# A change to a kernel

A Trainium2 kernel in raw Bass. Each change is traced through the code before it is run; then its result is given, and at the end why.

## The inputs

From the reference program:

~~~python
D_MODEL = 1024
BATCH = 1
SEQ = 512
DEPTH = 2
DEC_BATCH = 8
DEC_SEQ = 8
PAST_LEN = 2048
PAGE_SIZE = 128
N_EVEN = (DEPTH + 1) // 2
N_ODD = DEPTH // 2
ALPHA = (2 * DEPTH) ** 0.25
BETA = (8 * DEPTH) ** -0.25
LN_EPS = 1e-5
RMS_EPS = 1e-6
F32 = jnp.float32
A_WIDTH = D_MODEL // 2
POOL_WINDOWS = (2, 4, 8, 16)
A_GROUPS = len(POOL_WINDOWS)
A_GROUP_DIM = A_WIDTH // A_GROUPS
POOL_BUF = max(POOL_WINDOWS) - 1
B_WIDTH = D_MODEL // 2
B_HEADS = 4
B_HEAD_DIM = B_WIDTH // B_HEADS
CHUNK = 128
EVEN_IN = A_WIDTH + 2 * B_WIDTH
C_WIDTH = D_MODEL // 2
C_HEAD_DIM = 64
C_HEADS = C_WIDTH // C_HEAD_DIM
C_DECAY_LORA = 64
C_ICLR_LORA = 64
C_GATE_LORA = 128
C_COLS = 3 * C_WIDTH + C_DECAY_LORA + C_ICLR_LORA + C_GATE_LORA
RWKV_GN_EPS = 64e-5
D_HEADS = 8
D_NOPE = 64
D_ROPE = 32
D_VDIM = 64
Q_LORA = 256
KV_LORA = 128
D_WIDTH = D_HEADS * D_VDIM
D_COLS = Q_LORA + KV_LORA + D_ROPE
ODD_IN = C_COLS + D_COLS
MLA_SCALE = (D_NOPE + D_ROPE) ** -0.5
ROPE_BASE = 10000.0
~~~

The reference program's inputs, by name, type and shape:

~~~text
x_prompt: float32 [1, 512, 1024]
x_sample: float32 [8, 8, 1024]
state_pool_buf: float32 [1, 8, 15, 512]
state_rwkv: float32 [1, 8, 8, 64, 64]
state_shift: float32 [1, 8, 1, 1792]
cache_ckv: float32 [1, 160, 128, 128]
cache_kpe: float32 [1, 160, 128, 32]
page_table: int32 [8, 16]
ln_g: float32 [2, 2, 1024]
ln_b: float32 [2, 2, 1024]
w_in_even: float32 [1, 1024, 1536]
pool_w: float32 [1, 4, 128, 128]
pool_scale: float32 [1, 512]
sgu_ln_g: float32 [1, 512]
sgu_ln_b: float32 [1, 512]
sgu_w: float32 [1, 4, 128, 128]
sgu_b: float32 [1, 4, 128]
w_out_even: float32 [1, 1024, 1024]
w_in_odd: float32 [1, 1024, 2208]
rwkv_mu: float32 [1, 1792]
rwkv_w0: float32 [1, 512]
rwkv_w2: float32 [1, 64, 512]
rwkv_a0: float32 [1, 512]
rwkv_a2: float32 [1, 64, 512]
rwkv_g2: float32 [1, 128, 512]
rwkv_kk: float32 [1, 512]
rwkv_ka: float32 [1, 512]
rwkv_rk: float32 [1, 512]
rwkv_gn_g: float32 [1, 512]
rwkv_gn_b: float32 [1, 512]
mla_gq: float32 [1, 256]
mla_gkv: float32 [1, 128]
mla_wuq: float32 [1, 256, 768]
mla_wuk: float32 [1, 8, 128, 64]
mla_wuv: float32 [1, 8, 128, 64]
w_out_odd: float32 [1, 1024, 1024]
w_router: float32 [1024, 16]
router_bias: float32 [16]
w_gate: float32 [2, 16, 1024, 256]
w_up: float32 [2, 16, 1024, 256]
w_down: float32 [2, 16, 256, 1024]
~~~

## The kernel

This version passes the check below. Parts that the changes do not touch are left out, as marked.

~~~python
from contextlib import ExitStack
import numpy as np
import concourse.bass as bass
from concourse import mybir
ALU = mybir.AluOpType
ACT = mybir.ActivationFunctionType
AX = mybir.AxisListType
F32 = mybir.dt.float32
P = 128
D_MODEL = 1024
KC = D_MODEL // P
SEQ = 512
DEC_B, DEC_T = 8, 8
NS = DEC_B * DEC_T
T = SEQ + NS
ROWS = [P] * (SEQ // P) + [NS]
NT = len(ROWS)
SPLITS = [(0, SEQ), (SEQ, NS)]
# ... lines 19 to 29 left out
Q_LORA, KV_LORA, D_ROPE, D_NOPE = 256, 128, 32, 64
# ... lines 31 to 34 left out
PAST = 2048
PAGE = 128
NPG = PAST // PAGE
N_EXP, EPG, NG = 16, 4, 4
D_EXP = 256
# ... lines 40 to 42 left out
NBANK = 8
BIG = 1e30
SLOT = 2048
NSLOT = 5
def constant_table():
    cols = {}
    parts = []
    at = 0
    def put(name, a):
        nonlocal at
        full = np.zeros((P, a.shape[1]), np.float32)
        full[:a.shape[0]] = a
        cols[name] = (at, a.shape[1])
        at += a.shape[1]
        parts.append(full)
    i = np.arange(P)[:, None]
    t = np.arange(P)[None, :]
    chunk = i // CH == t // CH
    sub = i // SUB == t // SUB
    put("ident", np.eye(P))
    put("lane", i % D_ROPE * 1.0)
    put("mNd", sub & (i < t))
    put("mNo", chunk & ~sub & (i < t))
    put("mG2", chunk & (i < t))
    put("mG3", -1.0 * (chunk & (i <= t)))
    put("mG4", chunk & (i <= t))
    put("mMd", sub & (i > t))
# ... lines 70 to 75 stand in the diff
    put("sNd", same & (i < t))
    put("sG3", -1.0 * (same & (i <= t)))
    put("sG4", same & (i <= t))
    put("sMd", same & (i > t))
    put("scum", np.concatenate([same & (i <= t), same & (i < t)], 1))
    put("ofbatch", i // DEC_T == np.arange(DEC_B)[None, :])
    q = np.arange(NS)[:, None] % DEC_T
    b, k = np.arange(DEC_B)[None, :, None], np.arange(NS)[None, None, :]
    seen = (k // DEC_T == b) & (k % DEC_T <= q[:, :, None])
    put("negS", np.where(seen, 0.0, -BIG).reshape(NS, -1))
    corr = np.ones((P, HB, 16))
    for g, w in enumerate(WINDOWS):
        corr[:, g] = (w / np.minimum(w, np.arange(16) + 1.0))[None]
    put("corr", corr.reshape(P, -1))
    put("iota", np.tile(np.arange(N_EXP) - float(N_EXP), (P, 1)))
    put("headof", (np.arange(P)[:, None] // HD == np.arange(P)[None, :] // HD) * 1.0)
    pos = np.concatenate([np.arange(SEQ), PAST + np.tile(np.arange(DEC_T), DEC_B)]).astype(np.float32)
    half = D_ROPE // 2
# ... lines 94 to 103 left out
CONST, CCOL = constant_table()
LAYERS = 2
JOBS = {}
N_JOBS = 0
def reserve(name, n=1):
    global N_JOBS
    JOBS[name] = (N_JOBS, n)
    N_JOBS += n
# ... lines 112 to 116 left out
for layer in range(LAYERS):
    L = f"{layer}."
# ... lines 119 to 123 left out
    else:
# ... lines 125 to 143 left out
        for u in range(N_ATT + LAG):
            if u < N_ATT:
                if u % 4 == 0:
                    reserve(f"q{u // 4}", 4)
                reserve(f"S{u}")
            if u >= LAG:
                reserve(f"PT{u - LAG}")
                reserve(f"O{u - LAG}")
                if (u - LAG) % 4 == 3:
                    reserve(f"yd{(u - LAG) // 4}")
        for b in range(DEC_B + 1):
            if b < DEC_B:
                reserve(f"Sb{b}", 5)
            if b > 0:
                reserve(f"PTb{b - 1}", 3)
                reserve(f"Ob{b - 1}")
        reserve("ydS")
# ... lines 161 to 175 stand in the diff
    BLOCKS.append((key, last_job))
for n in range(6):
    block(("ein", n), job("au", 4 * n + 3) if n < 4 else job("v", NT - 1))
for layer in range(LAYERS):
    if layer == 1:
        for n in range(9):
            block(("oin", n), job("c", 4 * n + 3) if n < 7 else job("dtok", NT - 1))
        for n in range(NSLOT):
            block(("scratch", n), job("ydS"))
# ... lines 185 to 192 stand in the diff
def columns(spec):
    at, out = 0, {}
    for name, n in spec:
        out[name] = (at, n)
        at += n
    return out, at
# ... lines 199 to 203 left out
def pack(spec, width, parts):
    out = np.zeros((P, width), np.float32)
    for name, a in parts.items():
        at, n = spec[name]
        out[:a.shape[0], at:at + n] = np.asarray(a).reshape(a.shape[0], n)
    return out
def lay_out(i):
    f = lambda name: np.asarray(i[name])
    rep = lambda a: np.broadcast_to(a.reshape(1, -1), (P, a.size))
    colsof = lambda a: a.reshape(-1, P).T
    def chunks(w):
        return w.reshape(-1, P, w.shape[1]).transpose(1, 0, 2)
    stream = np.zeros((len(LOADED), P, SLOT), np.float32)
    for r, n in enumerate(LOADED):
        kind, *rest = BLOCKS[n][0]
        if kind in ("ein", "oin"):
            w = chunks(f("w_in_even" if kind == "ein" else "w_in_odd")[0][:, 256 * rest[0]:256 * rest[0] + 256])
            stream[r].reshape(P, KC, 256)[:, :, 0:w.shape[2]] = w
# ... lines 222 to 227 stand in the diff
    xp = f("x_prompt")[0]
    x = np.zeros((P, NT, D_MODEL), np.float32)
    x[:, 0:4] = xp.reshape(4, P, D_MODEL).transpose(1, 0, 2)
    x[0:NS, 4] = xs
    xT = np.concatenate([xp, xs]).T.reshape(KC, P, T).transpose(1, 0, 2).reshape(P, -1)
# ... lines 233 to 236 left out
    for b in range(DEC_B):
        q = slice(DEC_T * b, DEC_T * b + DEC_T)
# ... lines 239 to 243 left out
    buf = f("state_pool_buf")[0].reshape(DEC_B, POOL_BUF, HB, P).transpose(3, 2, 0, 1).reshape(P, -1)
# ... lines 245 to 273 left out
def lay_back(o):
# ... lines 275 to 283 left out
    return (prompt(o["x"]), sample(o["x"]), pool_p, pool_s, o["sgu"].reshape(1, DEC_B, DEC_T, 512), st_p, st_s,
            sh[0:1].reshape(1, 1, 1, C_COLS), sh[1:].reshape(1, DEC_B, 1, C_COLS),
            prompt(o["ckv"])[None], sample(o["ckv"])[None], prompt(o["kpe"])[None], sample(o["kpe"])[None])
def program(nc, A, outs, upto=99):
    ctx = ExitStack()
    with ctx:
        def sb(name, cols, rows=P):
            return ctx.enter_context(nc.sbuf_tensor(name, [rows, cols], F32))
        def sem(name):
            return ctx.enter_context(nc.semaphore(name))
        banks = [ctx.enter_context(nc.psum_tensor(f"bank{b}", [P, 512], F32)) for b in range(NBANK)]
        const = sb("const", CONST.shape[1])
        x_t = sb("x", NT * D_MODEL)
        acc_t = sb("acc", NT * D_MODEL)
        xT_t = sb("xT", KC * T)
        cat_t = sb("cat", KC * T)
        ring = sb("ring", NSLOT * SLOT)
# ... lines 301 to 307 stand in the diff
            v = t[:, at:at + n]
            names = "abcd"[:len(shape)]
            if len(shape) > 1:
                v = v.rearrange(f"p ({' '.join(names)}) -> p {' '.join(names)}", **dict(zip(names, shape)))
            return v
        x = view(x_t, 0, NT, D_MODEL)
        acc = view(acc_t, 0, NT, D_MODEL)
        xT = view(xT_t, 0, KC, T)
        cat = view(cat_t, 0, KC, T)
        def c(name, rows=P):
            at, n = CCOL[name]
            return const[0:rows, at:at + n]
        def slot(n, *shape):
            return view(ring, (n % NSLOT) * SLOT, *shape)
        ident = c("ident")
# ... lines 323 to 326 left out
        filled = [sem(f"filled{b}") for b in range(NBANK)]
        emptied = [sem(f"emptied{b}") for b in range(NBANK)]
        slot_loaded = [sem(f"slot_loaded{s}") for s in range(NSLOT)]
# ... lines 330 to 345 left out
        ln_scaled = sem("ln_scaled")
        ln_done = sem("ln_done")
        stored = sem("stored")
        pooled_ready = sem("pooled_ready")
        vn_var = sem("vn_var")
# ... lines 351 to 356 stand in the diff
        kpe_rows = sem("kpe_rows")
        mla_loaded = sem("mla_loaded")
        page_loaded = [sem(f"page_loaded{i}") for i in range(2)]
        kpe_loaded = [sem(f"kpe_loaded{i}") for i in range(2)]
        pc_begun = sem("pc_begun")
# ... lines 362 to 384 left out
        def bank(n, *shape):
            b = banks[n % NBANK]
            if not shape:
                return b[:, :]
            m = int(np.prod(shape))
            names = "abcd"[:len(shape)]
            v = b[:, 0:m]
            if len(shape) > 1:
                v = v.rearrange(f"p ({' '.join(names)}) -> p {' '.join(names)}", **dict(zip(names, shape)))
            return v
        def claim(pe, n):
            if n >= NBANK:
                pe.wait_ge(emptied[n % NBANK], n // NBANK)
        def done(ins, n):
            ins.then_inc(filled[n % NBANK], 1)
        def take(eng, n):
            eng.wait_ge(filled[n % NBANK], n // NBANK + 1)
        def give(ins, n):
            ins.then_inc(emptied[n % NBANK], 1)
        def landed(eng, first, count):
            for n in range(max(first, first + count - NBANK), first + count):
# ... lines 406 to 411 stand in the diff
            pe.wait_ge(slot_loaded[n % NSLOT], 16 * loads)
            return n
        def stepper(eng, s):
            count = [0]
            def step(ins):
                count[0] += 1
                ins.then_inc(s, 1)
                eng.wait_ge(s, count[0])
            return step
        uT = view(work, 0, HB, T)
        aP = view(work, 2304, HB, 16 + SEQ)
        aS = view(work, 2304 + 2112, HB, DEC_B, POOL_BUF + DEC_T)
        o = 2304 + 2112 + 736
        vn = view(work, o, NT, A_W)
        o += NT * A_W
        sumP = view(work, o, 2, 16 + SEQ)
        o += 2 * (16 + SEQ)
        sumS = view(work, o, 2, DEC_B, POOL_BUF + DEC_T)
        o += 2 * DEC_B * (POOL_BUF + DEC_T)
        even = work[:, o:o + EV_W]
        even_at = o
        o += EV_W
        vstat = view(work, o, NT, HB, 6)
        o += NT * HB * 6
        vmv = view(work, o, NT, HB, 2)
        o += NT * HB * 2
        vrstd = view(work, o, NT, HB)
        o += NT * HB
        assert o <= WORK, o
        def ev(name, *shape):
            return view(work, even_at + EV[name][0], *shape)
        poolw, pscale = ev("poolw", HB, P), ev("pscale", HB)
        WT, WTs = ev("sguT", HB, P), ev("sguTs", HB, NS)
        sbias, sbiasS = ev("sbias", HB, P), ev("sbiasS", HB, NS)
# ... lines 446 to 472 stand in the diff
        stateS = view(work, o, 4, DEC_B, HD)
        o += 4 * DEC_B * HD
        stateP = view(work, o, 4, HD)
        o += 4 * HD
        cqT = view(work, o, 2, T)
        o += 2 * T
        ckvT = view(work, o, T)
        o += T
        kpeT = view(work, o, T)
        o += T
        ckv = view(work, o, NT, KV_LORA)
        o += NT * KV_LORA
        xs_at = o
        xs = view(work, o, CT, T)
        o += CT * T
        assert o <= WORK, o
# ... lines 489 to 557 left out
        assert 2 * SW + 2 * (NPG + 1) * NS + 2048 <= NSLOT * SLOT
        table = ctx.enter_context(nc.sbuf_tensor("table", [1, DEC_B * NPG], mybir.dt.int32))
        kpe_row = ctx.enter_context(nc.sbuf_tensor("kpe_row", [P, 4 * DEC_B], mybir.dt.int32))
        def mla(name, *shape):
            return view(work, ml_at + ML[name][0], *shape)
        wuqn, wuqp, wuqs = mla("wuqn", 2, NH, D_NOPE), mla("wuqp", 2, 2, P), mla("wuqs", 2, 2, P)
        wukT, wuv = mla("wukT", NH, KV_LORA), mla("wuv", NH, HD)
        def tok(tile):
            return slice(P * tile, P * tile + ROWS[tile])
        def store(eng, dst, src):
            n_stores[0] += 1
            eng.dma_start(dst, src).then_inc(stored, 16)
        block = ctx.enter_context(nc.Block())
# ... lines 571 to 577 stand in the diff
                    sp.dma_start(x_t[:, :], A["x"]).then_inc(x_loaded, 16)
                if key[0] == "wout" and key[1:] == (1, 0):
                    sp.wait_ge(table_loaded, 32)
                    landed_all(sp, f"yT{NT - 1}")
                    for b in range(DEC_B):
                        ids = [sp.value_load(table[0:1, b * NPG + i:b * NPG + i + 1], min_val=0,
                                             max_val=A["pages"].shape[0] - 1) for i in range(NPG)]
                        if b >= 2:
                            landed(sp, job(f"Ob{b - 2}"), 1)
                        dst = (xT_t if b % 2 == 0 else acc_t)[:, 0:2 * PGW].rearrange("p (w n) -> p w n", w=2)
# ... lines 588 to 603 stand in the diff
            store(pool, outs["pool_p"].rearrange("p (g r) -> p g r", g=HB), aP[:, :, 16 + SEQ - POOL_BUF:])
            pool.wait_ge(buf_in_place, 1)
            store(pool, outs["pool_s"].rearrange("p (g b r) -> p g b r", g=HB, b=DEC_B), aS[:, :, :, DEC_T:])
            pool.wait_ge(vn_ready, NT)
            store(pool, outs["sgu"], vn[0:NS, NT - 1, :])
            landed_all(pool, "0.out")
            pool.dma_start(wr, A["wr"].rearrange("p (c e) -> p c e", c=KC)).then_inc(router_loaded, 16)
# ... lines 611 to 616 stand in the diff
            pool.dma_start(work[:, rw_at:rw_at + RW_W], A["rwkv"]).then_inc(rwkv_loaded, 16)
            pool.dma_start(stateS, A["state"].rearrange("p (j b v) -> p j b v", j=4, b=DEC_B)).then_inc(state_loaded, 16)
            pool.wait_ge(xs_ready, CT)
            store(pool, outs["shift"].rearrange("p (c n) -> p c n", c=CT), shout)
            pool.wait_ge(mla_rows, 1)
            store(pool, outs["ckv"].rearrange("p (n c) -> p n c", n=NT), ckv)
            store(pool, outs["kpe"].rearrange("p (n c) -> p n c", n=NT), kp4[:, :, 0, :])
            landed_all(pool, f"yT{NT - 1}")
            pool.dma_start(work[:, ml_at:ml_at + ML_W], A["mla"]).then_inc(mla_loaded, 16)
# ... lines 626 to 629 left out
            for b in range(DEC_B):
                if b >= 2:
                    landed(pool, job(f"Ob{b - 2}"), 1)
                for i in range(4):
                    pool.indirect_dma_start(
                        out=kr[b % 2][:, P * i:P * i + P], out_offset=None,
                        in_=A["pages_kpe"].rearrange("g r n -> (g r) n"),
# ... lines 637 to 642 stand in the diff
        @block.tensor
        def _(pe):
            def transpose_x(name, norm):
                for tile in range(NT):
                    r = ROWS[tile]
                    if norm:
                        pe.wait_ge(ln_done, NT * (norm - 1) + tile + 1)
                    for g in range(2):
                        n = job(name, 2 * tile + g)
                        claim(pe, n)
                        for k in range(4):
                            i = pe.transpose(bank(n, 4, P)[:, k, 0:r], x[0:r, tile, P * (4 * g + k):P * (4 * g + k + 1)],
                                             ident[0:r, 0:r])
                        done(i, n)
            def out_projection(layer, name):
                for half in range(2):
                    w = [weights(pe, ("wout", layer, 2 * half + q)) for q in range(2)]
                    for tile in range(NT):
                        n = job(name, NT * half + tile)
                        claim(pe, n)
                        for q in range(2):
                            for k in range(KC):
                                i = pe.matmul(bank(n)[0:ROWS[tile], 256 * q:256 * q + 256], cat[:, k, tok(tile)],
                                              slot(w[q], KC, 256)[:, k, :], start=(k == 0), stop=(k == KC - 1))
                        done(i, n)
            def mixture(layer):
                L = f"{layer}."
                transpose_x(L + "mT", 2 * layer + 1)
                landed_all(pe, L + "mT")
                pe.wait_ge(router_loaded, 32)
                n = job(L + "router")
                claim(pe, n)
                for tile in range(NT):
                    for k in range(KC):
# ... lines 677 to 691 stand in the diff
                    landed(pe, job(f"{L}e{e}"), 8)
                    for half in range(2):
                        for tile in range(NT):
                            n = job(f"{L}e{e}", 8 + NT * half + tile)
                            claim(pe, n)
                            for k in range(2):
                                i = pe.matmul(bank(n)[0:ROWS[tile], :], hT[:, e % 2, k, tok(tile)],
                                              slot(w, 2, D_MODEL)[:, k, 512 * half:512 * half + 512],
                                              start=(k == 0), stop=(k == 1))
                            done(i, n)
            pe.wait_ge(xT_loaded, 16)
            for m in range(8):
                w = weights(pe, ("ein", m // 2))
                for s, (a, nn) in enumerate(SPLITS):
                    n = job("au", 2 * m + s)
                    claim(pe, n)
                    for k in range(KC):
# ... lines 709 to 741 left out
            def odd():
# ... lines 743 to 800 left out
                for tile in range(NT):
                    r = ROWS[tile]
                    tri = c("cum") if r == P else c("scum", r)
# ... lines 804 to 935 left out
            def latent_attention():
# ... lines 937 to 1016 left out
                def batch_values(b):
                    pe.wait_ge(snorm_s, b + 1)
                    for g in range(3):
                        n = job(f"PTb{b}", g)
                        claim(pe, n)
                        for k in range(8 if g < 2 else 1):
                            at = P * (8 * g + k)
# ... lines 1024 to 1054 left out
        def _(act):
            step = stepper(act, act_step)
            def copy_xT(name):
                for tile in range(NT):
                    n = job(name, 2 * tile)
                    take(act, n)
                    give(act.copy(xT[:, 0:4, tok(tile)], bank(n, 4, P)[:, :, 0:ROWS[tile]]), n)
            def norm(k):
# ... lines 1063 to 1065 left out
                for tile in range(NT):
                    r = ROWS[tile]
                    act.activation(x[0:r, tile, :], acc[0:r, tile, :], ACT.Identity, bias=nmr[0:r, tile:tile + 1],
                                   scale=rstd[0:r, tile:tile + 1]).then_inc(ln_scaled, 1)
            def mixture(layer):
                L = f"{layer}."
                copy_xT(L + "mT")
                n = job(L + "router")
# ... lines 1074 to 1085 stand in the diff
                    n = job("au", 2 * m + s)
                    take(act, n)
                    give(act.activation(uT[:, m - 4, a:a + nn], bank(n)[:, 0:nn], ACT.Gelu), n)
            for tile in range(NT):
                n = job("v", tile)
                take(act, n)
                give(act.activation(vn[0:ROWS[tile], tile, :], bank(n)[0:ROWS[tile], :], ACT.Gelu), n)
            act.wait_ge(even_loaded, 16)
            for g in range(HB):
                for s, (a, nn) in enumerate(SPLITS):
# ... lines 1096 to 1245 left out
        def _(dve):
# ... lines 1247 to 1252 left out
            def norm(k):
# ... lines 1254 to 1262 left out
                dve.tensor_scalar(rstd, mv[:, :, 1], LN_EPS, None, ALU.add).then_inc(ln_var, 1)
# ... lines 1264 to 1267 left out
                for tile in range(NT):
# ... lines 1269 to 1271 left out
                    dve.tensor_tensor(x[0:r, tile, :], x[0:r, tile, :], lnp[0:r, D_MODEL:], ALU.add).then_inc(ln_done, 1)
            def residual(name):
                for half in range(2):
                    for tile in range(NT):
# ... lines 1276 to 1278 left out
                        cols = slice(512 * half, 512 * half + 512)
# ... lines 1280 to 1289 left out
            def route(layer):
                n = job(f"{layer}.router")
                landed(dve, n, 1)
                dve.wait_ge(router_loaded, 32)
                step(dve.tensor_tensor(biased, score, rbias.unsqueeze(1).broadcast_to([P, NT, N_EXP]), ALU.add))
                b4 = biased.rearrange("p t (g e) -> p t g e", g=NG)
                first = True
                for i in range(EPG):
                    for j in range(i + 1, EPG):
                        step(dve.tensor_tensor(gs if first else gt, b4[:, :, :, i], b4[:, :, :, j], ALU.add))
                        if not first:
                            step(dve.tensor_tensor(gs, gs, gt, ALU.max))
                        first = False
                first_of(gm, gs, NG)
                gmb = gm.unsqueeze(3).broadcast_to([P, NT, NG, EPG])
                v4 = lambda a: a.rearrange("p t (g e) -> p t g e", g=NG)
                step(dve.tensor_scalar(gt, gm, BIG, -BIG, ALU.mult, ALU.add))
                step(dve.tensor_tensor(v4(t0), v4(biased), gmb, ALU.mult))
                step(dve.tensor_tensor(v4(t0), v4(t0), gt.unsqueeze(3).broadcast_to([P, NT, NG, EPG]), ALU.add))
# ... lines 1309 to 1321 stand in the diff
                for tile in range(NT):
                    r = ROWS[tile]
# ... lines 1324 to 1350 stand in the diff
            dve.wait_ge(even_loaded, 16)
            step(dve.tensor_tensor(WT, WT, c("triu").unsqueeze(1).broadcast_to([P, HB, P]), ALU.mult))
            dve.tensor_tensor(WTs[0:NS], WTs[0:NS], c("triu", NS)[:, 0:NS].unsqueeze(1).broadcast_to([NS, HB, NS]),
                              ALU.mult).then_inc(mask_applied, 1)
            dve.wait_ge(buf_loaded, 16)
# ... lines 1356 to 1366 left out
            landed(dve, job("au"), 8)
# ... lines 1368 to 1401 left out
            dve.tensor_scalar(vrstd, vmv[:, :, :, 1], LN_EPS, None, ALU.add).then_inc(vn_var, 1)
            dve.wait_ge(vn_std, 1)
            step(dve.reciprocal(vrstd, vrstd))
            for tile in range(NT):
# ... lines 1406 to 1411 left out
                dve.tensor_tensor(vn[0:r, tile, :], vn[0:r, tile, :], sgb[0:r, :], ALU.add).then_inc(vn_ready, 1)
# ... lines 1413 to 1427 left out
            def odd():
# ... lines 1429 to 1472 left out
                half = D_ROPE // 2
# ... lines 1474 to 1524 left out
                for tile in range(NT):
                    r = ROWS[tile]
                    for q in range(2):
# ... lines 1528 to 1530 left out
                        at = (slice(None), slice(2 * q, 2 * q + 2), tok(tile))
# ... lines 1532 to 1548 left out
            def recurrence(tile):
# ... lines 1550 to 1558 left out
                for step_name in (STEPS if prompt else STEPS_S):
                    for s in range(2):
# ... lines 1561 to 1575 left out
                        elif step_name in ("X1", "X2", "X3", "Z", "TT"):
# ... lines 1577 to 1579 left out
                            else:
                                before = {"X2": "X1", "X3": "X2", "Z": "X3", "TT": "Z"}[step_name]
# ... lines 1582 to 1638 left out
                dve.tensor_scalar(grs[0:r], gmv[0:r, :, 1], GN_EPS, None, ALU.add).then_inc(gn_var, 1)
# ... lines 1640 to 1651 left out
            def latent_attention():
# ... lines 1653 to 1669 left out
                dve.sem_inc(qpe_ready, 1) if False else dve.memset(rinv[:, 0:1], 0.0).then_inc(qpe_ready, 1)
# ... lines 1671 to 1696 left out
                def batch_peak(b):
                    row = sS[0:NS, b % 2, :]
# ... lines 1699 to 1709 left out
                for b in range(DEC_B):
# ... lines 1711 to 1713 left out
                    row = sS[0:NS, b % 2, :]
                    dve.tensor_scalar(row, row, rinv[0:NS, 2:3], None, ALU.mult).then_inc(snorm_s, 1)
# ... lines 1716 to 1737 left out
~~~

## The check

Each version is built for the chip and then run in the instruction-level simulator with its race detector on. The run must end, and the outputs must be finite and agree with the reference within bounds. A version can fail by a data race, a semaphore race, a deadlock, NaN or inf, wrong values, a read of memory that it has not written, or a refusal by the build. The simulator fills memory that was never written with NaN and refuses most reads of bytes that still belong to an earlier tile. The race detector takes semaphore waits and drains, with what follows from them, as order. Queue order serves between TensorE's matmuls and transposes, except in the row-tile case below; on another engine it does not order a compute instruction's write after an earlier compute instruction's read, whatever the distance. It also counts as data races, when nothing orders them, two engines on one PSUM bank and 32-partition quadrant, reads included; two matmuls from different row tiles of one tiling mode into one bank and quadrant; and two Pool instructions in which different Q7 cores both read or both write the same 16 partitions, the cores being counted from each operand's start partition. A wait on an engine's compute instruction covers its earlier compute instructions. Most reads of SBUF or PSUM bytes last written under another tensor's name are refused, padding included.

## Change 1, to the kernel above

~~~diff
--- before.py
+++ after.py
@@ -70,6 +70,9 @@
     put("cum", np.concatenate([chunk & (i <= t), chunk & (i < t)], 1))
     put("triu", i <= t)
     put("negtri", np.where(t <= i, 0.0, -BIG))
+    put("before", i < t)
+    put("ones", np.ones((P, P)))
+    put("rowbase", np.tile(P * np.arange(N_EXP) * 1.0, (P, 1)))
     i = np.arange(NS)[:, None]
     t = np.arange(NS)[None, :]
     same = i // DEC_T == t // DEC_T
@@ -161,15 +164,27 @@
     reserve(L + "out", 2 * NT)
     reserve(L + "mT", 2 * NT)
     reserve(L + "router")
+    reserve(L + "pos")
     for e in range(N_EXP):
         reserve(f"{L}e{e}", 8 + 2 * NT)
 def job(name, i=0):
     first, n = JOBS[name]
     assert 0 <= i < n, (name, i)
     return first + i
+SPARSE = ["T0", "T1", "GU", "HT", "D0", "D1"]
+SPARSE_ORDER = {}
+for kind in ("T0", "T1"):
+    SPARSE_ORDER[0, kind] = len(SPARSE_ORDER)
+for e in range(N_EXP + 1):
+    for at, kind in ((e + 1, "T0"), (e + 1, "T1"), (e - 1, "HT"), (e, "GU"), (e - 1, "D0"), (e - 1, "D1")):
+        if 0 <= at < N_EXP:
+            SPARSE_ORDER[at, kind] = len(SPARSE_ORDER)
+def sparse_job(layer, e, kind):
+    return job(f"{layer}.e0") + SPARSE_ORDER[e, kind]
 def unit_job(tile, step, parity):
     return job(f"unit{tile}", 2 * (STEPS if tile < NT - 1 else STEPS_S).index(step) + parity)
 BLOCKS = []
+FIRST_EXPERT_BLOCK = []
 BLOCK_AT = {}
 def block(key, last_job):
     BLOCK_AT[key] = len(BLOCKS)
@@ -185,8 +200,10 @@
     for n in range(4):
         block(("wout", layer, n), job(f"{layer}.out", NT * (n // 2) + NT - 1))
     for e in range(N_EXP):
-        block(("w_gate", layer, e), job(f"{layer}.e{e}", 6))
-        block(("w_up", layer, e), job(f"{layer}.e{e}", 7))
+        if e == 0:
+            FIRST_EXPERT_BLOCK.append(len(BLOCKS))
+        for q in range(2):
+            block(("w_gu", layer, e, q), job(f"{layer}.e{e}", 7))
         block(("w_down", layer, e), job(f"{layer}.e{e}", 7 + 2 * NT))
 LOADED = [n for n, (key, _) in enumerate(BLOCKS) if key[0] != "scratch"]
 ROW_AT = {n: i for i, n in enumerate(LOADED)}
@@ -222,6 +239,9 @@
         elif kind == "wout":
             w = f("w_out_even" if rest[0] == 0 else "w_out_odd")[0]
             stream[r] = chunks(w[:, 256 * rest[1]:256 * rest[1] + 256]).reshape(P, SLOT)
+        elif kind == "w_gu":
+            both = [chunks(f(k)[rest[0], rest[1]])[:, 4 * rest[2]:4 * rest[2] + 4] for k in ("w_gate", "w_up")]
+            stream[r] = np.concatenate(both, 2).reshape(P, SLOT)
         else:
             stream[r] = chunks(f(kind)[rest[0], rest[1]]).reshape(P, SLOT)
     xs = f("x_sample").reshape(NS, D_MODEL)
@@ -301,7 +321,7 @@
         lnp = sb("lnp", 2 * D_MODEL)
         stat = sb("stat", 512)
         router = sb("router", (KC + 1) * N_EXP)
-        WORK = 16740
+        WORK = 16450
         work = sb("work", WORK)
         def view(t, at, *shape):
             n = int(np.prod(shape))
@@ -351,6 +371,15 @@
         vn_std = sem("vn_std")
         vn_ready = sem("vn_ready")
         gates_ready = sem("gates_ready")
+        sel_ready = sem("sel_ready")
+        rows_ready = sem("rows_ready")
+        rows_cleared = sem("rows_cleared")
+        scattered = [sem(f"scattered{k}") for k in range(LAYERS)]
+        xg_loaded = [[sem(f"xg_loaded{k}{i}") for i in range(2)] for k in range(LAYERS)]
+        silu_done = [sem(f"silu_done{k}") for k in range(LAYERS)]
+        y_stored = [sem(f"y_stored{k}") for k in range(LAYERS)]
+        combined = [sem(f"combined{k}") for k in range(LAYERS)]
+        gathered = [[sem(f"gathered{k}{i}") for i in range(NT)] for k in range(LAYERS)]
         rwkv_loaded = sem("rwkv_loaded")
         state_loaded = sem("state_loaded")
         table_loaded = sem("table_loaded")
@@ -406,6 +435,11 @@
                 eng.wait_ge(emptied[n % NBANK], n // NBANK + 1)
         def landed_all(eng, name):
             landed(eng, *JOBS[name])
+        def ejob(layer, e, kind):
+            return sparse_job(layer, e, kind)
+        def is_crowded(eng, layer):
+            eng.wait_ge(rows_ready, layer + 1)
+            return eng.value_load(crowded[0:1, 0:1], min_val=0, max_val=1)
         def weights(pe, key):
             n = BLOCK_AT[key]
             loads = sum(1 for m in LOADED if m <= n and m % NSLOT == n % NSLOT)
@@ -446,27 +480,38 @@
         sgg, sgb = ev("sgg", A_W), ev("sgb", A_W)
         bufT = view(acc_t, 0, HB, DEC_B, POOL_BUF)
         pooled = view(acc_t, 512, HB, T)
+        wr = view(router, 0, KC, N_EXP)
+        rbias = view(router, KC * N_EXP, N_EXP)
         hT = view(work, 0, 2, 2, T)
         hg = view(work, 2304, 2, 2, T)
         o = 4608
-        wr = view(router, 0, KC, N_EXP)
-        rbias = view(router, KC * N_EXP, N_EXP)
         g_ = []
-        for _ in range(6):
+        for _ in range(7):
             g_.append(view(work, o, NT, N_EXP))
             o += NT * N_EXP
-        score, biased, t0, t1, sel, gates = g_
-        gs = view(work, o, NT, NG)
-        o += NT * NG
-        gt = view(work, o, NT, NG)
-        o += NT * NG
-        gm = view(work, o, NT, NG)
-        o += NT * NG
+        score, biased, t0, t1, sel, both, gates = g_
+        gs, gt, gm = (view(work, o + NT * NG * i, NT, NG) for i in range(3))
+        o += 3 * NT * NG
         s1 = view(work, o, NT)
-        o += NT
-        s2 = view(work, o, NT)
-        o += NT
-        assert o <= WORK
+        s2 = view(work, o + NT, NT)
+        row = view(work, o + 2 * NT, NT, 2)
+        gate2 = view(work, o + 4 * NT, NT, 2)
+        total = view(work, o + 6 * NT, N_EXP)
+        o += 6 * NT + N_EXP
+        assert o <= 5600, o
+        o = 5600
+        xg = view(work, o, 2, D_MODEL)
+        xgT = view(work, o + 2048, 2, KC, P)
+        hgS = view(work, o + 4096, D_EXP)
+        hS = view(work, o + 4352, 2, D_EXP)
+        hTS = view(work, o + 4864, 2, 2, P)
+        yS = view(work, o + 5376, 2, D_MODEL)
+        yg = view(work, o, NT, 2, D_MODEL)
+        zero = work[:, WORK - D_MODEL - 16:WORK - 16]
+        rowi = ctx.enter_context(nc.sbuf_tensor("rowi", [P, NT * 2], mybir.dt.int32))
+        crowded = ctx.enter_context(nc.sbuf_tensor("crowded", [1, 1], mybir.dt.int32))
+        xrows = nc.dram_tensor("xrows", [N_EXP * P, D_MODEL], F32).ap()
+        yrows = nc.dram_tensor("yrows", [N_EXP * P, D_MODEL], F32).ap()
         o = 0
         rw_at = o
         o += RW_W
@@ -571,7 +616,14 @@
         @block.sync
         def _(sp):
             sp.dma_start(xT_t[:, :], A["xT"]).then_inc(xT_loaded, 16)
-            for n, (key, _) in enumerate(BLOCKS):
+            def load(n, last_job):
+                if last_job is not None:
+                    take(sp, last_job)
+                if BLOCKS[n][0][0] != "scratch":
+                    sp.dma_start(slot(n, SLOT), A["stream"][ROW_AT[n]]).then_inc(slot_loaded[n % NSLOT], 16)
+            n = 0
+            while n < len(BLOCKS):
+                key = BLOCKS[n][0]
                 if n == 2:
                     sp.dma_start(const[:, :], A["const"]).then_inc(const_loaded, 16)
                 if n == 5:
@@ -588,16 +640,60 @@
                         for i, page in enumerate(ids):
                             src = A["pages"][bass.ds(page, 1), :, :].rearrange("o p n -> p (o n)")
                             sp.dma_start(dst[:, :, P * i:P * i + P], src.rearrange("p (w n) -> p w n", w=2)).then_inc(page_loaded[b % 2], 16)
-                if n >= NSLOT:
-                    take(sp, BLOCKS[n - NSLOT][1])
-                if key[0] != "scratch":
-                    sp.dma_start(slot(n, SLOT), A["stream"][ROW_AT[n]]).then_inc(slot_loaded[n % NSLOT], 16)
+                if key[0] in ("w_gu", "w_down") and n - NSLOT >= FIRST_EXPERT_BLOCK[key[1]]:
+                    layer = key[1]
+                    rest = range(n, FIRST_EXPERT_BLOCK[layer] + 3 * N_EXP)
+                    flag = is_crowded(sp, layer)
+                    with sp.If(flag > 0):
+                        for m in rest:
+                            load(m, BLOCKS[m - NSLOT][1])
+                    with sp.Else():
+                        for m in rest:
+                            _, _, e, *q = BLOCKS[m - NSLOT][0]
+                            load(m, ejob(layer, e, "GU" if q else "D1"))
+                    n = rest.stop
+                    continue
+                load(n, BLOCKS[n - NSLOT][1] if n >= NSLOT else None)
+                n += 1
         @block.gpsimd
         def _(pool):
             def ln_params(k):
                 pool.dma_start(lnp[:, :], A["ln"][k].partition_broadcast(P)).then_inc(ln_loaded, 16)
+            def pool_mixture(layer):
+                flag = is_crowded(pool, layer)
+                with pool.If(flag > 0):
+                    pool.nop()
+                with pool.Else():
+                    pool.wait_ge(rows_cleared, 16)
+                    for tile in range(NT):
+                        r = ROWS[tile]
+                        for k in range(2):
+                            pool.indirect_dma_start(
+                                out=xrows, out_offset=bass.IndirectOffsetOnAxis(ap=rowi[0:r, 2 * tile + k:2 * tile + k + 1], axis=0),
+                                in_=x[0:r, tile, :], in_offset=None).then_inc(scattered[layer], 16)
+                    pool.wait_ge(scattered[layer], 32 * NT)
+                    def load_rows(e):
+                        pool.dma_start(xg[:, e % 2, :], xrows[P * e:P * e + P, :]).then_inc(xg_loaded[layer][e % 2], 16)
+                    load_rows(0)
+                    load_rows(1)
+                    for e in range(N_EXP):
+                        if e + 2 < N_EXP:
+                            take(pool, ejob(layer, e, "T1"))
+                            load_rows(e + 2)
+                        landed(pool, ejob(layer, e, "D0"), 2)
+                        pool.dma_start(yrows[P * e:P * e + P, :], yS[:, e % 2, :]).then_inc(y_stored[layer], 16)
+                    pool.wait_ge(y_stored[layer], 16 * N_EXP)
+                    for tile in range(NT):
+                        r = ROWS[tile]
+                        for k in range(2):
+                            pool.indirect_dma_start(
+                                out=yg[0:r, tile, k, :], out_offset=None, in_=yrows,
+                                in_offset=bass.IndirectOffsetOnAxis(ap=rowi[0:r, 2 * tile + k:2 * tile + k + 1], axis=0))\
+                                .then_inc(gathered[layer][tile], 16)
             pool.dma_start(even, A["even"]).then_inc(even_loaded, 16)
             pool.wait_ge(cleared, 1)
+            pool.dma_start(xrows.rearrange("(e p) d -> p e d", p=P), zero.unsqueeze(1).broadcast_to([P, N_EXP, D_MODEL]))\
+                .then_inc(rows_cleared, 16)
             pool.dma_start(bufT, A["buf"].rearrange("p (g b r) -> p g b r", g=HB, b=DEC_B)).then_inc(buf_loaded, 16)
             ln_params(0)
             landed_all(pool, "au")
@@ -611,6 +707,7 @@
             pool.dma_start(rbias, A["rbias"]).then_inc(router_loaded, 16)
             pool.wait_ge(ln_done, NT)
             ln_params(1)
+            pool_mixture(0)
             pool.dma_start(table[:, :], A["table"]).then_inc(table_loaded, 16)
             pool.dma_start(kpe_row[:, :], A["table_kpe"]).then_inc(table_loaded, 16)
             pool.wait_ge(ln_scaled, 2 * NT)
@@ -637,6 +734,7 @@
                         in_offset=bass.IndirectOffsetOnAxis(ap=kpe_row[:, 4 * b + i:4 * b + i + 1], axis=0))                        .then_inc(kpe_loaded[b % 2], 16)
             pool.wait_ge(ln_done, 3 * NT)
             ln_params(3)
+            pool_mixture(1)
             pool.wait_ge(ln_done, 2 * LAYERS * NT)
             store(pool, outs["x"], x_t[:, :])
             pool.wait_ge(stored, 16 * n_stores[0])
@@ -677,15 +775,82 @@
                         i = pe.matmul(bank(n, NT, N_EXP)[0:ROWS[tile], tile, :], xT[:, k, tok(tile)], wr[:, k, :],
                                       start=(k == 0), stop=(k == KC - 1))
                 done(i, n)
+                n = job(L + "pos")
+                pe.wait_ge(sel_ready, layer + 1)
+                claim(pe, n)
+                pos = bank(n, NT + 1, N_EXP)
+                for tile in range(NT + 1):
+                    m = P if tile == NT else ROWS[tile]
+                    for q in range(min(tile, NT - 1) + 1):
+                        r = ROWS[q]
+                        tri = c("before", r)[:, 0:m] if q == tile else c("ones", r)[:, 0:m]
+                        i = pe.matmul(pos[0:m, tile, :], tri, both[0:r, q, :], start=(q == 0),
+                                      stop=(q == min(tile, NT - 1)))
+                done(i, n)
+                flag = is_crowded(pe, layer)
+                with pe.If(flag > 0):
+                    every_expert(layer)
+                with pe.Else():
+                    own_tokens(layer)
+            def own_tokens(layer):
+                def turn_rows(e):
+                    pe.wait_ge(xg_loaded[layer][e % 2], 16 * (e // 2 + 1))
+                    for g in range(2):
+                        n = ejob(layer, e, f"T{g}")
+                        claim(pe, n)
+                        for k in range(4):
+                            i = pe.transpose(bank(n, 4, P)[:, k, :], xg[:, e % 2, P * (4 * g + k):P * (4 * g + k + 1)], ident)
+                        done(i, n)
+                def hidden(e):
+                    w = [weights(pe, ("w_gu", layer, e, q)) for q in range(2)]
+                    landed(pe, ejob(layer, e, "T0"), 2)
+                    n = ejob(layer, e, "GU")
+                    claim(pe, n)
+                    for k in range(KC):
+                        i = pe.matmul(bank(n), xgT[:, e % 2, k, :], slot(w[k // 4], 4, 512)[:, k % 4, :],
+                                      start=(k == 0), stop=(k == KC - 1))
+                    done(i, n)
+                def turn_hidden(e):
+                    landed(pe, ejob(layer, e, "GU"), 1)
+                    n = ejob(layer, e, "HT")
+                    claim(pe, n)
+                    for k in range(2):
+                        i = pe.transpose(bank(n, 4, P)[:, k, :], hS[:, e % 2, P * k:P * k + P], ident)
+                    done(i, n)
+                def output(e):
+                    w = weights(pe, ("w_down", layer, e))
+                    landed(pe, ejob(layer, e, "HT"), 1)
+                    for half in range(2):
+                        n = ejob(layer, e, f"D{half}")
+                        if half == 0 and e >= 2:
+                            pe.wait_ge(y_stored[layer], 16 * (e - 1))
+                        claim(pe, n)
+                        for k in range(2):
+                            i = pe.matmul(bank(n), hTS[:, e % 2, k, :], slot(w, 2, D_MODEL)[:, k, 512 * half:512 * half + 512],
+                                          start=(k == 0), stop=(k == 1))
+                        done(i, n)
+                turn_rows(0)
+                for e in range(N_EXP + 1):
+                    if e + 1 < N_EXP:
+                        turn_rows(e + 1)
+                    if e > 0:
+                        turn_hidden(e - 1)
+                    if e < N_EXP:
+                        hidden(e)
+                    if e > 0:
+                        output(e - 1)
+            def every_expert(layer):
+                L = f"{layer}."
                 for e in range(N_EXP):
-                    w = [weights(pe, (kind, layer, e)) for kind in ("w_gate", "w_up")]
+                    w = [weights(pe, ("w_gu", layer, e, q)) for q in range(2)]
                     for m in range(2):
                         for s, (a, nn) in enumerate(SPLITS):
                             for u in range(2):
                                 n = job(f"{L}e{e}", 4 * m + 2 * s + u)
                                 claim(pe, n)
                                 for k in range(KC):
-                                    i = pe.matmul(bank(n)[:, 0:nn], slot(w[u], KC, 256)[:, k, P * m:P * m + P],
+                                    at = D_EXP * u + P * m
+                                    i = pe.matmul(bank(n)[:, 0:nn], slot(w[k // 4], 4, 512)[:, k % 4, at:at + P],
                                                   xT[:, k, a:a + nn], start=(k == 0), stop=(k == KC - 1))
                                 done(i, n)
                     w = weights(pe, ("w_down", layer, e))
@@ -1074,12 +1239,34 @@
                 take(act, n)
                 act.activation(score[:, 0:4, :], bank(n, NT, N_EXP)[:, 0:4, :], ACT.Sigmoid).then_inc(act_step, 1)
                 give(act.activation(score[0:NS, 4, :], bank(n, NT, N_EXP)[0:NS, 4, :], ACT.Sigmoid), n)
-                for e in range(N_EXP):
-                    for m in range(2):
-                        for s, (a, nn) in enumerate(SPLITS):
-                            n = job(f"{L}e{e}", 4 * m + 2 * s)
+                flag = is_crowded(act, layer)
+                with act.If(flag > 0):
+                    for e in range(N_EXP):
+                        for m in range(2):
+                            for s, (a, nn) in enumerate(SPLITS):
+                                n = job(f"{L}e{e}", 4 * m + 2 * s)
+                                take(act, n)
+                                give(act.activation(hg[:, e % 2, m, a:a + nn], bank(n)[:, 0:nn], ACT.Silu), n)
+                with act.Else():
+                    for e in range(-1, N_EXP + 1):
+                        if e + 1 < N_EXP:
+                            n = ejob(layer, e + 1, "T0")
                             take(act, n)
-                            give(act.activation(hg[:, e % 2, m, a:a + nn], bank(n)[:, 0:nn], ACT.Silu), n)
+                            give(act.copy(xgT[:, (e + 1) % 2, 0:4, :], bank(n, 4, P)), n)
+                        if e > 0:
+                            n = ejob(layer, e - 1, "HT")
+                            take(act, n)
+                            give(act.copy(hTS[:, (e - 1) % 2, :, :], bank(n, 2, P)), n)
+                        if 0 <= e < N_EXP:
+                            n = ejob(layer, e, "GU")
+                            take(act, n)
+                            if e > 0:
+                                landed(act, ejob(layer, e - 1, "GU"), 1)
+                            act.activation(hgS, bank(n)[:, 0:D_EXP], ACT.Silu).then_inc(silu_done[layer], 1)
+                        if e > 0:
+                            n = ejob(layer, e - 1, "D0")
+                            take(act, n)
+                            give(act.copy(yS[:, (e - 1) % 2, 0:512], bank(n)), n)
                 norm(2 * layer + 1)
             for m in range(4, 8):
                 for s, (a, nn) in enumerate(SPLITS):
@@ -1309,13 +1496,31 @@
                 first_of(sel, t0, N_EXP)
                 step(dve.scalar_tensor_tensor(t0, sel, -2 * BIG, t0, ALU.mult, ALU.add))
                 first_of(t1, t0, N_EXP)
-                step(dve.tensor_tensor(sel, sel, t1, ALU.add))
-                step(dve.tensor_tensor(gates, sel, score, ALU.mult))
+                dve.tensor_tensor(both, sel, t1, ALU.add).then_inc(sel_ready, 1)
+                dve.wait_ge(sel_ready, layer + 1)
+                step(dve.tensor_tensor(gates, both, score, ALU.mult))
                 step(dve.tensor_reduce(s2, gates, AX.X, ALU.add))
                 step(dve.reciprocal(s2, s2))
                 dve.tensor_tensor(gates, gates, s2.unsqueeze(2).broadcast_to([P, NT, N_EXP]), ALU.mult)\
                     .then_inc(gates_ready, 1)
                 dve.wait_ge(gates_ready, layer + 1)
+                n = job(f"{layer}.pos")
+                take(dve, n)
+                pos = bank(n, NT + 1, N_EXP)
+                base = c("rowbase")
+                dve.tensor_tensor(t0[:, 0:4], pos[:, 0:4], base.unsqueeze(1).broadcast_to([P, 4, N_EXP]), ALU.add)
+                dve.tensor_tensor(t0[0:NS, 4], pos[0:NS, 4], base[0:NS], ALU.add)
+                give(dve.tensor_copy(total, pos[:, NT]), n)
+                landed(dve, n, 1)
+                for k, one in enumerate((sel, t1)):
+                    step(dve.tensor_tensor(biased, one, t0, ALU.mult))
+                    step(dve.tensor_reduce(row[:, :, k], biased, AX.X, ALU.add))
+                    step(dve.tensor_tensor(biased, one, gates, ALU.mult))
+                    step(dve.tensor_reduce(gate2[:, :, k], biased, AX.X, ALU.add))
+                step(dve.tensor_copy(rowi[:, :], row.rearrange("p t k -> p (t k)")))
+                step(dve.tensor_reduce(s1[:, 0:1], total, AX.X, ALU.max))
+                step(dve.tensor_scalar(s1[:, 0:1], s1[:, 0:1], float(P), None, ALU.is_gt))
+                dve.tensor_copy(crowded[0:1, 0:1], s1[0:1, 0:1]).then_inc(rows_ready, 1)
             def mixture(layer):
                 L = f"{layer}."
                 copy_xT(L + "mT")
@@ -1324,27 +1529,60 @@
                     i = dve.tensor_scalar(acc[0:r, tile, :], x[0:r, tile, :], ALPHA, None, ALU.mult)
                 step(i)
                 route(layer)
-                for e in range(N_EXP):
-                    for m in range(2):
-                        for s, (a, nn) in enumerate(SPLITS):
-                            n = job(f"{L}e{e}", 4 * m + 2 * s)
-                            landed(dve, n, 1)
-                            take(dve, n + 1)
-                            give(dve.tensor_tensor(hT[:, e % 2, m, a:a + nn], hg[:, e % 2, m, a:a + nn],
-                                                   bank(n + 1)[:, 0:nn], ALU.mult), n + 1)
-                    for half in range(2):
+                flag = is_crowded(dve, layer)
+                with dve.If(flag > 0):
+                    for e in range(N_EXP):
+                        for m in range(2):
+                            for s, (a, nn) in enumerate(SPLITS):
+                                n = job(f"{L}e{e}", 4 * m + 2 * s)
+                                landed(dve, n, 1)
+                                take(dve, n + 1)
+                                give(dve.tensor_tensor(hT[:, e % 2, m, a:a + nn], hg[:, e % 2, m, a:a + nn],
+                                                       bank(n + 1)[:, 0:nn], ALU.mult), n + 1)
+                        for half in range(2):
+                            for tile in range(NT):
+                                r = ROWS[tile]
+                                n = job(f"{L}e{e}", 8 + NT * half + tile)
+                                take(dve, n)
+                                cols = slice(512 * half, 512 * half + 512)
+                                give(dve.scalar_tensor_tensor(acc[0:r, tile, cols], bank(n)[0:r, :], gates[0:r, tile, e:e + 1],
+                                                              acc[0:r, tile, cols], ALU.mult, ALU.add), n)
+                    landed_all(dve, f"{L}e{N_EXP - 1}")
+                with dve.Else():
+                    for e in range(-1, N_EXP + 1):
+                        if e + 1 < N_EXP:
+                            n = ejob(layer, e + 1, "T1")
+                            take(dve, n)
+                            give(dve.tensor_copy(xgT[:, (e + 1) % 2, 4:8, :], bank(n, 4, P)), n)
+                        if 0 <= e < N_EXP:
+                            n = ejob(layer, e, "GU")
+                            dve.wait_ge(silu_done[layer], e + 1)
+                            give(dve.tensor_tensor(hS[:, e % 2, :], hgS, bank(n)[:, D_EXP:], ALU.mult), n)
+                        if e > 0:
+                            n = ejob(layer, e - 1, "D1")
+                            take(dve, n)
+                            give(dve.tensor_copy(yS[:, (e - 1) % 2, 512:], bank(n)), n)
+                    for k in range(2):
                         for tile in range(NT):
                             r = ROWS[tile]
-                            n = job(f"{L}e{e}", 8 + NT * half + tile)
-                            take(dve, n)
-                            cols = slice(512 * half, 512 * half + 512)
-                            give(dve.scalar_tensor_tensor(acc[0:r, tile, cols], bank(n)[0:r, :], gates[0:r, tile, e:e + 1],
-                                                          acc[0:r, tile, cols], ALU.mult, ALU.add), n)
-                landed_all(dve, f"{L}e{N_EXP - 1}")
+                            if k == 0:
+                                dve.wait_ge(gathered[layer][tile], 32)
+                            else:
+                                dve.wait_ge(combined[layer], tile + 1)
+                            i = dve.scalar_tensor_tensor(acc[0:r, tile, :], yg[0:r, tile, k, :], gate2[0:r, tile, k:k + 1],
+                                                         acc[0:r, tile, :], ALU.mult, ALU.add)
+                            i.then_inc(combined[layer], 1)
+                    dve.wait_ge(combined[layer], 2 * NT)
+                    landed(dve, ejob(layer, N_EXP - 1, "D1") - NBANK + 1, NBANK)
+                    skipped = (N_EXP * (8 + 2 * NT) - N_EXP * len(SPARSE)) // NBANK
+                    for b in range(NBANK):
+                        dve.sem_inc(filled[b], skipped)
+                        dve.sem_inc(emptied[b], skipped)
                 norm(2 * layer + 1)
             dve.memset(aP[:, :, 0:16], 0.0)
             dve.memset(stat[:, :], 0.0)
             dve.memset(vmv, 0.0)
+            dve.memset(zero, 0.0)
             step(dve.memset(acc_t[:, :], 0.0))
             dve.memset(aS[:, :, :, 0:1], 0.0).then_inc(cleared, 1)
             dve.wait_ge(const_loaded, 16)
~~~

### Trace

1. Hunks in order.
- Constants gain `before`, `ones` and `rowbase`.
- One `pos` job per layer, plus `SPARSE_ORDER` (96 jobs) laid over the dense numbers.
- Expert blocks become `w_gu` ×2 and `w_down`, with a matching stream layout.
- `WORK` goes 16740 → 16450.
- Semaphores: `sel_ready`, `rows_ready`, `rows_cleared`, `scattered`, `xg_loaded`, `silu_done`, `y_stored`, `combined`, `gathered`.
- Views `xg`, `xgT`, `hgS`, `hS`, `hTS`, `yS`, `yg`, `zero`; tensors `rowi`, `crowded`, `xrows`, `yrows`.
- SP branches on the flag for block loads; Pool clears, scatters, loads, stores and gathers rows; PE adds `pos` and `own_tokens`; ACT and DVE get both branches; DVE adds ranks and combine, then bumps `filled` and `emptied`.

2. Space in `work`. The small mixture views end at 4608 + 7·80 + 60 + 30 + 16 = 5274, below 5600. `xg` is 5600..7648, `xgT` ..9696, `hgS` ..9952, `hS` ..10464, `hTS` ..10976, `yS` ..13024. `yg` is 5600..15840, `zero` 15410..16434. All are under 16450. The odd layout's assert depends on `RW_W`, which is left out. SBUF growth is 272 constant columns plus 11, against 290 removed: no net growth apart from padding.

3. Is `zero` intact while the clear reads it? The memset precedes the DVE instruction that increments `cleared`, and Pool waits on that. The next user is `yg`, tile 4; `pool.wait_ge(rows_cleared, 16)` precedes it in the sparse branch. Each scatter into `xrows` also follows that wait, which closes both.

4. Ranks. For tile 0 only `before` is used (i < t, strict). Tile 4 takes `ones` for q = 0..3 with m = 64, then `before`. Index 5 is the total, five matmuls with `ones`. Columns are 6·16 = 96 in one bank, and the groups run one after another, so a later start flag hurts no open sum. DVE reads after `take(dve, n)`. `row` = rank + 128e. Rows 64..127 of tile 4 carry a large negative t0 into `rowi`; only `0:r` is used as an index. How such a value casts to int32 the Trainium skill does not say; it is never consumed.

5. Job numbers on PE: T0(0), T1(0); e=0: T0(1), T1(1), GU(0); e=1: T(2), HT(0), GU(1), D0(0), D1(0); e=16: HT(15), D0(15), D1(15). The loop building `SPARSE_ORDER` gives the same sequence, and its guard drops the same ends. Count 6·16 = 96.

6. Skips. Dense jobs 16·18 = 288, sparse 96, difference 192, so 24 per bank. Both counts divide by 8, so bank phase holds. Can the bump on `filled` meet a pending sparse wait? DVE first waits `landed(dve, D1(15) - 7, 8)` and all gathers; ACT, PE, Pool and SP have passed their sparse waits on that path, because PE needed every SP load. SP's next dense wait, for job 7 of expert 14, is near 33 of 36 per bank, while sparse work reaches 12; only the bump meets it. Order holds.

7. Ring. SP's `load` for block 3(e+1)+1 needs block 3e−1 = down(e−1), freed by D1(e−1), which PE does before hidden(e+1). Blocks 3 and 4 are loaded before the branch for hidden(1). `*q` is `[0]` or `[1]` for `w_gu`, a non-empty list, so GU is chosen; `w_down` gives `[]`, so D1. No cycle.

8. Input rows. `load_rows(e + 2)` is issued after `take(pool, T1(e))`, and PE had waited `16 * (e // 2 + 1)` on the parity semaphore before T1(e). Each `xg_loaded[layer][parity]` therefore has one load in flight, so only that load can meet the wait.

9. Hidden buffers. `xgT` slot (e+1)%2 is rewritten after T0(e+1) is filled, which follows hidden(e−1) on PE. `hgS` is guarded by `landed(act, GU(e-1), 1)`. ACT and DVE share the GU bank, but DVE waits `silu_done` ≥ e+1. `hS` slot e%2 is rewritten after GU(e), behind HT(e−2). `hTS` likewise lies behind output(e−3). Each overwrite has an edge.

10. Output rows. Pool, per expert, runs `landed(pool, D0(e), 2)` and then a DMA of `yS[:, e % 2]` with `.then_inc(y_stored[layer], 16)`. PE, before D0(e) with e ≥ 2, runs `pe.wait_ge(y_stored[layer], 16 * (e - 1))`. At e=2 the value is 16 and the meaning is store 0. Which stores may be in flight then? Store 0 is issued after D(0) is emptied. Pool next needs T1(1), already filled, and D0(1), D1(1) emptied. PE finished output(1) earlier, then does turn_rows(3) and hidden(3)... 

11. Correction of the last item: between output(1) and output(2), PE does turn_rows(4), turn_hidden(2) and hidden(3). ACT and DVE can drain D(1) during that time, so store 1 can be issued before PE reaches its wait. Does Pool wait for store 0 before store 1? The loop has no `y_stored` wait; the only one is `16 * N_EXP` after it. So stores 0 and 1 both add to `y_stored[0]`.

12. Can the wrong one count? The Trainium skill's DMA page says the sixteen engines finish independently, each posting its own +1, that nothing orders DMAs across engines, and that two DMAs in flight on one semaphore let a wait pass before the first has landed. Eight increments from each of two outstanding stores would give 16. PE then proceeds, and ACT's copy into `yS` may overwrite what the older store still reads. Middle trip e=8: wait 112. Last trip e=15: wait 224, stores 13 and 14. No parity split exists here, unlike `xg_loaded`. The ambiguity stands at e=15.

13. Remaining places. `scattered` waits the full 160, `y_stored` finally the full 256, `gathered[tile]` the full 32: unambiguous. `combined` is incremented by DVE alone, and the second pass reads acc after tile+1. `yg` overwrites the sparse buffers only after every D has landed. Early stores from the odd buffers depend on `stored` waits in omitted lines; no finding rests there. If an expert drew over 128 rows the dense branch would run; 1152/16 = 72 on average makes the sparse branch likelier.

14. Weighing. Layout, ranks, job numbering and ring order hold on the printed lines. The `y_stored` wait can be met by increments of either of two outstanding stores, starting in layer 0. The consequent overwrite of `yS` is the same fault seen as memory, but the semaphore is met first. The forecast is a semaphore race; the doubt is whether the detector treats same-queue DMA increments as ordered.

Verdict before the run: it fails with a semaphore race (chance of passing: 33 in 100).

### Result

The version failed with a semaphore race.

~~~text
SemaphoreRace: Pool (I-2445) increments semaphore 156:y_stored0 from 224 to 240 and is not ordered after PE (I-5765)'s wait for it >= 224, which can be met by Pool (I-2442) (incremented it to 224) and also by this update: on hardware the wait may pass after either.
~~~

## Trying a fix

Step 11 found it, and step 12 named the last trip: PE's wait for `y_stored0` at 224 means stores 0 to 13, while store 14's update to 240 may be in flight. One repair is to keep one outstanding store per semaphore, so the count is split by `e % 2`.

~~~diff
--- before.py
+++ after.py
@@ -378,5 +378,5 @@
         xg_loaded = [[sem(f"xg_loaded{k}{i}") for i in range(2)] for k in range(LAYERS)]
         silu_done = [sem(f"silu_done{k}") for k in range(LAYERS)]
-        y_stored = [sem(f"y_stored{k}") for k in range(LAYERS)]
+        y_stored = [[sem(f"y_stored{k}{i}") for i in range(2)] for k in range(LAYERS)]
         combined = [sem(f"combined{k}") for k in range(LAYERS)]
         gathered = [[sem(f"gathered{k}{i}") for i in range(NT)] for k in range(LAYERS)]
@@ -682,6 +682,7 @@
                             load_rows(e + 2)
                         landed(pool, ejob(layer, e, "D0"), 2)
-                        pool.dma_start(yrows[P * e:P * e + P, :], yS[:, e % 2, :]).then_inc(y_stored[layer], 16)
-                    pool.wait_ge(y_stored[layer], 16 * N_EXP)
+                        pool.dma_start(yrows[P * e:P * e + P, :], yS[:, e % 2, :]).then_inc(y_stored[layer][e % 2], 16)
+                    for i in range(2):
+                        pool.wait_ge(y_stored[layer][i], 16 * (N_EXP // 2))
                     for tile in range(NT):
                         r = ROWS[tile]
@@ -824,5 +825,5 @@
                         n = ejob(layer, e, f"D{half}")
                         if half == 0 and e >= 2:
-                            pe.wait_ge(y_stored[layer], 16 * (e - 1))
+                            pe.wait_ge(y_stored[layer][e % 2], 16 * (e // 2))
                         claim(pe, n)
                         for k in range(2):
~~~

Before D0(e), `16 * (e // 2)` counts every store of that parity through e-2. Store e waits for D0(e), hence follows PE's wait. The final waits are 128 on each semaphore, all sixteen stores. The change adds two semaphores and no SBUF; no new cycle appears. The main risk is a fault hidden behind this one, in the indirect scatters, the bumps of `filled` and `emptied`, or left-out lines. Chance of passing: 70 in 100.

The patched version passed the check.

The pass confirms that splitting `y_stored` by `e % 2` removes the reported race and that no other fault stops this check; the patched version was not run on a chip. The patch cures the fault. Neighbouring stores may still overlap, and the price is two more semaphores. The other new semaphores that DMAs raise repeatedly need no such split: `xg_loaded` is already split, and `scattered` and `gathered` are waited on in full.

## Why change 1 failed

The Trainium skill's DMA page gives the rule: two DMAs in flight on one semaphore can satisfy a wait before the first has landed. Before the change no such store existed, since DVE added each expert's output from PSUM straight into `acc`. A chip could be harmed too (not run): ACT and DVE could overwrite `yS` while the older store still reads it, spoiling `yrows`.

The trace in hindsight. Steps 11 and 12 decided it: no `y_stored` wait between stores, and "Last trip e=15: wait 224, stores 13 and 14". Step 10 is false in "then does turn_rows(3) and hidden(3)": after output(1) PE runs turn_rows(4), turn_hidden(2) and hidden(3), as step 11 corrects. The recounts of 96 sparse jobs, 24 skips per bank, views ending at 5274 and `scattered` at 160 hold. The result settles the doubt in step 14: sharing one Pool queue is not by itself taken as ordering the increments of two DMAs. Steps 2 and 13 left the odd layout and some `stored` waits to left-out lines, and no finding rested on them.

To carry over. When several DMAs raise one semaphore and a consumer waits on a running count, check whether a DMA that the wait does not count is ordered after that wait, or after the increments that the wait counts. If it is ordered after neither, the count does not identify which DMA finished, even when all come from one queue. One semaphore per buffer half does, provided the next DMA on that half meets the same test.
